# RMS-normalised gated convolution and squared-ReLU MLP layer with residual adds

A Trainium2 kernel in raw Bass, and a series of changes to it. Each change is traced through the code, then its result is given.

The kernel runs blocks of 16 weight tiles of 512 columns: 12 for the convolution input, 4 for its output, then up and down blocks of the MLP. The sync engine loads weights four tiles at a time into the two slots of `w_raw`. The scalar engine copies each tile into `w_hi`, the vector engine writes the remainder into `w_lo`, and the tensor engine makes three products per tile into each of four PSUM banks, with even and odd blocks on opposite halves of the eight. The vector engine drains the finished block while it splits tiles of the next, doing the scaling, gating, convolution taps and squared ReLU, largely through the scratch `tmp`, and the residual adds. Order between engines comes from counted semaphores such as `w_lo_ready`, `w_used`, `bank_free` and `z_ready`, and `link` makes the vector engine wait for its own instruction to finish.

## The inputs

The reference program's inputs, by name, type and shape:

~~~text
x: float32 [1, 512, 2048]
mix_norm: float32 [1, 2048]
mlp_norm: float32 [1, 2048]
mlp_w1: float32 [1, 2048, 8192]
mlp_w2: float32 [1, 8192, 2048]
conv_w_in: float32 [1, 2048, 6144]
conv_w: float32 [1, 3, 2048]
conv_w_out: float32 [1, 2048, 2048]
nsa_w_in: float32 [0, 2048, 5168]
nsa_q_gain: float32 [0, 128]
nsa_k_gain: float32 [0, 3, 128]
nsa_cmp_pos: float32 [0, 2, 32, 128]
nsa_cmp_w1: float32 [0, 2, 4096, 128]
nsa_cmp_w2: float32 [0, 2, 128, 128]
nsa_w_out: float32 [0, 2048, 2048]
pool_w: float32 [0, 4, 512, 512]
pool_scale: float32 [0, 2048]
sb_w_in: float32 [0, 2048, 6144]
sb_q_gain: float32 [0, 128]
sb_k_gain: float32 [0, 128]
sb_w_out: float32 [0, 2048, 2048]
~~~

## The kernel

This version passes the check below.

~~~python
from contextlib import ExitStack
import concourse.bass as bass
from concourse import mybir
P = 128
F32 = mybir.dt.float32
F32R = mybir.dt.float32r
ALU = mybir.AluOpType
ACT = mybir.ActivationFunctionType
AX = mybir.AxisListType
EPS = 1e-6
KT = 16
BW = 512
NT = BW // P
RING = 4
GRAN = 4
TAKE_AT = (4, 6, 8, 10)
NRAW = 2
def conv_mlp_layer(nc, x, mix_norm, mlp_norm, w1, w2, conv_w_in, conv_w, conv_w_out, out):
    S, D = x.shape
    FF = w1.shape[1]
    CW = conv_w.shape[0]
    MT = S // P
    DT = D // P
    NQ = D // BW
    NC = FF // D
    assert S == BW and DT == KT and MT == NT and CW == 3 and NQ == 4
    IN0 = 0
    OUT0 = IN0 + 3 * NQ
    MLP0 = OUT0 + NQ
    NB = MLP0 + 2 * NQ * NC
    x_v = x.rearrange("(m p) d -> p m d", p=P)
    out_v = out.rearrange("(m p) d -> p m d", p=P)
    w_in_v = conv_w_in.rearrange("(k p) n -> p k n", p=P)
    w_out_v = conv_w_out.rearrange("(k p) n -> p k n", p=P)
    w1_v = w1.rearrange("(k p) n -> p k n", p=P)
    w2_v = w2.rearrange("(k p) n -> p k n", p=P)
    with ExitStack() as ctx:
        def sb(name, shape, dt):
            return ctx.enter_context(nc.sbuf_tensor(name, shape, dt))
        def sem(name):
            return ctx.enter_context(nc.semaphore(name))
        resid = sb("resid", [P, MT, D], F32)
        h_hi = sb("h_hi", [P, DT, S], F32R)
        h_lo = sb("h_lo", [P, DT, S], F32R)
        z_hi = sb("z_hi", [P, KT, S], F32R)
        z_lo = sb("z_lo", [P, KT, S], F32R)
        w_raw = sb("w_raw", [P, NRAW, GRAN, BW], F32)
        w_hi = sb("w_hi", [P, RING, BW], F32R)
        w_lo = sb("w_lo", [P, RING, BW], F32R)
        u_pad = sb("u_pad", [P, NT, CW - 1 + S], F32)
        tmp = sb("tmp", [P, 2, S], F32)
        rstd_b = sb("rstd_b", [P, S], F32)
        ident = sb("ident", [P, P], F32)
        cols = sb("cols", [P, (2 + CW) * DT], F32)
        sumsq = sb("sumsq", [P, MT, NQ], F32)
        stat = sb("stat", [P, 5, MT], F32)
        var, root, r0, r1, rstd = (stat[:, i, :] for i in range(5))
        ones = tmp[:, 0, 0:P]
        diag = tmp[:, 1, :].rearrange("p (m t) -> p m t", t=P)
        squares = tmp[:].rearrange("p a s -> p (a s)")
        rows = u_pad[:, 0, 0:P]
        NR = (2 + CW) * DT
        ps = [ctx.enter_context(nc.psum_tensor(f"ps{i}", [P, BW], F32)) for i in range(2 * NT)]
        x_in = [sem(f"x_in{m}") for m in range(MT)]
        rows_in = [sem(f"rows_in{i}") for i in range(3)]
        raw_in = [sem(f"raw_in{i}") for i in range(NRAW)]
        w_hi_ready = sem("w_hi_ready")
        w_lo_ready = sem("w_lo_ready")
        w_used = sem("w_used")
        bank_free = sem("bank_free")
        z_ready = sem("z_ready")
        turned = sem("turned")
        h_hi_ready = sem("h_hi_ready")
        h_lo_ready = sem("h_lo_ready")
        squared = sem("squared")
        var_ready = sem("var_ready")
        root_ready = sem("root_ready")
        diag_ready = sem("diag_ready")
        spread = sem("spread")
        rstd_ready = sem("rstd_ready")
        ident0 = sem("ident0")
        ident_ready = sem("ident_ready")
        cols_turned = sem("cols_turned")
        cols_ready = sem("cols_ready")
        summed = sem("summed")
        newton = sem("newton")
        conv_step = sem("conv_step")
        relu_step = sem("relu_step")
        u_ready = sem("u_ready")
        stored = sem("stored")
        mix_gain = cols[:, 0:DT]
        mlp_gain = cols[:, DT:2 * DT]
        def bank(b, i):
            return ps[NT * (b % 2) + i]
        block = ctx.enter_context(nc.Block())
        @block.sync
        def _(sp):
            for m in range(MT):
                sp.dma_start(resid[:, m, :], x_v[:, m, :]).then_inc(x_in[m], 16)
            def load_block(b, view, k0, c0, free=True):
                for g in range(KT // GRAN):
                    tile = view[:, bass.ds(k0 + GRAN * g, GRAN), bass.ds(c0, BW)]
                    if not isinstance(b, int):
                        tile = bass.AP(tile.tensor, sp.snap(tile.offset), tile.ap)
                    if free or g >= NRAW:
                        sp.wait_ge(w_lo_ready, KT * b + GRAN * (g + 1 - NRAW))
                    sp.dma_start(w_raw[:, g % NRAW, :, :], tile).then_inc(raw_in[g % NRAW], 16)
            for q in range(NQ):
                for j, part in enumerate((1, 2, 0)):
                    load_block(IN0 + 3 * q + j, w_in_v, 0, D * part + BW * q, free=q + j > 0)
            with sp.Fori(0, NQ) as n:
                load_block(OUT0 + n, w_out_v, 0, BW * n)
            with sp.Fori(0, NC) as c:
                with sp.Fori(0, NQ) as j:
                    load_block(MLP0 + 2 * NQ * c + j, w1_v, 0, D * c + BW * j)
                with sp.Fori(0, NQ) as n:
                    load_block(MLP0 + 2 * NQ * c + NQ + n, w2_v, KT * c, BW * n)
            for n in range(NQ):
                for m in range(MT):
                    sp.wait_ge(bank_free, NT * (NB - NQ + n) + m + 1)
                    sp.dma_start(out_v[:, m, BW * n:BW * (n + 1)],
                                 resid[:, m, BW * n:BW * (n + 1)]).then_inc(stored, 16)
            sp.wait_ge(stored, 16 * NQ * MT)
        @block.gpsimd
        def _(pool):
            pool.dma_start(rows[0:DT, :], mix_norm.rearrange("(k p) -> k p", p=P)).then_inc(rows_in[0], 16)
            pool.dma_start(rows[DT:2 * DT, :], mlp_norm.rearrange("(k p) -> k p", p=P)).then_inc(rows_in[1], 16)
            pool.dma_start(rows[2 * DT:NR, :], conv_w.rearrange("j (k p) -> (j k) p", p=P)).then_inc(rows_in[2], 16)
            nc.gpsimd.memset(ident[:], 0.0).then_inc(ident0, 1)
            pool.wait_ge(ident0, 1)
            nc.gpsimd.affine_select(out=ident[:], in_=ident[:], compare_op=ALU.not_equal, fill=1.0, base=0,
                                    pattern=[[-1, P]], channel_multiplier=1).then_inc(ident_ready, 1)
        @block.scalar
        def _(act):
            def split_hi(b, k, first=False):
                if k % GRAN == 0:
                    act.wait_ge(raw_in[k // GRAN % NRAW], 16 * (b * (KT // GRAN // NRAW) + k // (GRAN * NRAW) + 1))
                if not first or k >= RING:
                    act.wait_ge(w_used, KT * b + k + 1 - RING)
                nc.scalar.activation(w_hi[:, k % RING, :], w_raw[:, k // GRAN % NRAW, k % GRAN, :],
                                     ACT.Copy).then_inc(w_hi_ready, 1)
            squares_done = [0]
            def square(m, n, width):
                if squares_done[0]:
                    act.wait_ge(squared, squares_done[0])
                squares_done[0] += 1
                at = slice(width * n, width * (n + 1))
                nc.scalar.activation(squares[:, 0:width], resid[:, m, at], ACT.Square,
                                     accum_out=sumsq[:, m, n:n + 1]).then_inc(squared, 1)
            def h_part(kk, done, gain, bk):
                act.wait_ge(turned, done)
                nc.scalar.activation(h_hi[:, kk, :], ps[bk][:], ACT.Copy,
                                     scale=gain[:, kk:kk + 1]).then_inc(h_hi_ready, 1)
            for m in range(MT - 1):
                act.wait_ge(x_in[m], 16)
                square(m, 0, D // 2)
                square(m, 1, D // 2)
            act.wait_ge(cols_ready, 1)
            for k in range(KT):
                h_part(k, k + 1, mix_gain, NT + k % NT)
                split_hi(0, k, first=True)
                if k == 2:
                    act.wait_ge(x_in[MT - 1], 16)
                    square(MT - 1, 0, D // 2)
                    square(MT - 1, 1, D // 2)
                if k == 6:
                    act.wait_ge(var_ready, 1)
                    nc.scalar.activation(root, var, ACT.Sqrt).then_inc(root_ready, 1)
            with act.Fori(1, OUT0 + 1) as b:
                for k in range(KT):
                    split_hi(b, k)
            for n in range(NQ):
                b = OUT0 + 1 + n
                last = n == NQ - 1
                for k in range(KT):
                    split_hi(b, k)
                    m = k - (6 if last else 8)
                    if 0 <= m < MT:
                        act.wait_ge(bank_free, NT * (b - 1) + m + 1)
                        square(m, n, BW)
                    j = k - (8 if last else 11)
                    if 0 <= j < NT:
                        h_part(NT * n + j, DT + NT * n + j + 1, mlp_gain, NT * ((b - 1) % 2) + j)
                    if last and k == 13:
                        act.wait_ge(var_ready, 2)
                        nc.scalar.activation(root, var, ACT.Sqrt).then_inc(root_ready, 1)
            with act.Fori(MLP0 + 1, NB) as b:
                for k in range(KT):
                    split_hi(b, k)
        @block.vector
        def _(dve):
            def link(ins, on, value):
                ins.then_inc(on, 1)
                dve.wait_ge(on, value)
            def split_lo(b, k):
                dve.wait_ge(w_hi_ready, KT * b + k + 1)
                nc.vector.tensor_tensor(w_lo[:, k % RING, :], w_raw[:, k // GRAN % NRAW, k % GRAN, :],
                                        w_hi[:, k % RING, :].bitcast(F32), ALU.subtract).then_inc(w_lo_ready, 1)
            def h_part(kk, done, gain, bk):
                dve.wait_ge(h_hi_ready, done)
                nc.vector.scalar_tensor_tensor(out=h_lo[:, kk, :], in0=ps[bk][:], scalar=gain[:, kk:kk + 1],
                                               in1=h_hi[:, kk, :].bitcast(F32), op0=ALU.mult,
                                               op1=ALU.subtract).then_inc(h_lo_ready, 1)
            def mean_square(n, parts, done):
                dve.wait_ge(squared, done)
                link(nc.vector.tensor_reduce(rstd, sumsq[:, :, 0:parts], AX.X, ALU.add), summed, n)
                nc.vector.tensor_scalar(var, rstd, 1.0 / D, EPS, ALU.mult, ALU.add).then_inc(var_ready, 1)
                nc.vector.memset(ones, 1.0)
            def rstd_diagonals(n):
                dve.wait_ge(root_ready, n)
                link(nc.vector.reciprocal(r0, root), newton, 5 * n - 4)
                link(nc.vector.tensor_tensor(r1, r0, r0, ALU.mult), newton, 5 * n - 3)
                link(nc.vector.tensor_tensor(r1, r1, var, ALU.mult), newton, 5 * n - 2)
                link(nc.vector.tensor_scalar(r1, r1, -0.5, 1.5, ALU.mult, ALU.add), newton, 5 * n - 1)
                link(nc.vector.tensor_tensor(rstd, r0, r1, ALU.mult), newton, 5 * n)
                for m in range(MT):
                    ins = nc.vector.tensor_scalar(diag[:, m, :], ident[:], rstd[:, m:m + 1], None, ALU.mult)
                ins.then_inc(diag_ready, 1)
            def rstd_copy(n):
                dve.wait_ge(spread, n)
                nc.vector.tensor_copy(rstd_b[:], ps[NT][:]).then_inc(rstd_ready, 1)
            def take_c(b, i, bk, q):
                nc.vector.tensor_tensor(u_pad[:, i, CW - 1:], bk, rstd_b[:], ALU.mult).then_inc(bank_free, 1)
            def take_v(b, i, bk, q):
                link(nc.vector.tensor_tensor(tmp[:, 0, :], bk, rstd_b[:], ALU.mult), bank_free, NT * b + (i + 1))
                link(nc.vector.tensor_tensor(u_pad[:, i, CW - 1:], u_pad[:, i, CW - 1:], tmp[:, 0, :], ALU.mult),
                     u_ready, NT * q + (i + 1))
            def split_z(value, idx, on, count, ready):
                link(nc.vector.tensor_copy(z_hi[:, bass.ds(idx, 1), :], value), on, count)
                link(nc.vector.tensor_tensor(z_lo[:, bass.ds(idx, 1), :], value,
                                             z_hi[:, bass.ds(idx, 1), :].bitcast(F32), ALU.subtract), z_ready, ready)
            def take_b(b, i, bk, q):
                done = 5 * NT * q + 5 * i
                t, y = tmp[:, 0, :], tmp[:, 1, :]
                def taps(j):
                    return cols[:, bass.ds(NT * q + ((2 + j) * DT + i), 1)]
                link(nc.vector.tensor_tensor(t, bk, rstd_b[:], ALU.mult), bank_free, NT * b + (i + 1))
                link(nc.vector.tensor_scalar(y, u_pad[:, i, 0:S], taps(0), None, ALU.mult), conv_step, done + 1)
                for j in (1, 2):
                    link(nc.vector.scalar_tensor_tensor(out=y, in0=u_pad[:, i, j:j + S], scalar=taps(j), in1=y,
                                                        op0=ALU.mult, op1=ALU.add), conv_step, done + (1 + j))
                link(nc.vector.tensor_tensor(y, y, t, ALU.mult), conv_step, done + 4)
                split_z(tmp[:, 1:2, :], NT * q + i, conv_step, done + 5, NT * q + (i + 1))
            def take_up(b, i, bk, c, j):
                done = 2 * KT * c + (2 * NT * j + 2 * i)
                link(nc.vector.tensor_tensor(tmp[:, 0, :], bk, rstd_b[:], ALU.mult), bank_free, NT * b + (i + 1))
                link(nc.vector.scalar_tensor_tensor(out=tmp[:, 1, :], in0=tmp[:, 0, :], scalar=0.0, in1=tmp[:, 0, :],
                                                    op0=ALU.max, op1=ALU.mult), relu_step, done + 1)
                split_z(tmp[:, 1:2, :], NT * j + i, relu_step, done + 2, KT * c + (NT * j + (KT + i + 1)))
            def take_resid(m, bk, n):
                at = resid[:, m, bass.ds(BW * n, BW)]
                nc.vector.tensor_tensor(at, bk, at, ALU.add).then_inc(bank_free, 1)
            def block_step(b, parity, take):
                for k in range(KT):
                    split_lo(b + 1, k)
                    if k in TAKE_AT:
                        i = TAKE_AT.index(k)
                        if i == 0:
                            dve.wait_ge(w_used, KT * (b + 1))
                        take(i, ps[NT * parity + i][:])
            dve.wait_ge(cols_turned, 1)
            nc.vector.tensor_copy(cols[:], ps[0][:, 0:NR]).then_inc(cols_ready, 1)
            nc.vector.memset(u_pad[:, :, 0:CW - 1], 0.0)
            dve.wait_ge(cols_ready, 1)
            for k in range(KT):
                h_part(k, k + 1, mix_gain, NT + k % NT)
                split_lo(0, k)
                if k == 5:
                    mean_square(1, 2, 2 * MT)
                if k == 7:
                    rstd_diagonals(1)
            rstd_copy(1)
            with dve.Fori(0, NQ // 2) as two:
                for sub in range(2):
                    for t, take in enumerate((take_c, take_v, take_b)):
                        q = 2 * two + sub
                        b = 6 * two + (3 * sub + t)
                        block_step(b, (3 * sub + t) % 2, lambda i, bk: take(b, i, bk, q))
            for n in range(NQ):
                b = OUT0 + n
                last = n == NQ - 1
                for k in range(KT):
                    split_lo(b + 1, k)
                    if k == 4:
                        dve.wait_ge(w_used, KT * (b + 1))
                    for m in range(MT):
                        if k == (4 + m // 2 if last else 4 + m):
                            take_resid(m, ps[NT * (b % 2) + m][:], n)
                    j = k - (9 if last else 12)
                    if 0 <= j < NT:
                        h_part(NT * n + j, DT + NT * n + j + 1, mlp_gain, NT * (b % 2) + j)
                    if last and k == 12:
                        mean_square(2, NQ, 2 * MT + MT * NQ)
                    if last and k == 13:
                        rstd_diagonals(2)
            rstd_copy(2)
            def up_pair(c, half):
                for sub in range(2):
                    j = 2 * half + sub
                    b = 2 * NQ * c + (2 * half + (MLP0 + sub))
                    block_step(b, sub, lambda i, bk: take_up(b, i, bk, c, j))
            def down_step(c, n, sub):
                b = 2 * NQ * c + (n + (MLP0 + NQ))
                block_step(b, sub, lambda i, bk: take_resid(i, bk, n))
            def down_pair(c, half):
                for sub in range(2):
                    down_step(c, 2 * half + sub, sub)
            with dve.Fori(0, NC - 1) as c:
                with dve.Fori(0, NQ // 2) as half:
                    up_pair(c, half)
                with dve.Fori(0, NQ // 2) as half:
                    down_pair(c, half)
            with dve.Fori(0, NQ // 2) as half:
                up_pair(NC - 1, half)
            down_pair(NC - 1, 0)
            down_step(NC - 1, NQ - 2, 0)
            dve.wait_ge(w_used, KT * NB)
            for m in range(MT):
                take_resid(m, ps[NT + m][:], NQ - 1)
        @block.tensor
        def _(pe):
            def turn(kk, bk):
                for m in range(MT):
                    mm = nc.tensor.transpose(ps[bk][:, P * m:P * (m + 1)], resid[:, m, P * kk:P * (kk + 1)], ident[:])
                mm.then_inc(turned, 1)
            def spread_rstd(n):
                pe.wait_ge(diag_ready, n)
                for m in range(MT):
                    mm = nc.tensor.matmul(ps[NT][:, P * m:P * (m + 1)], ones, diag[:, m, :], start=True, stop=True)
                mm.then_inc(spread, 1)
            def products(b, k, parity, act_moving):
                pe.wait_ge(w_lo_ready, KT * b + (k + 1))
                for i in range(NT):
                    part = slice(P * i, P * (i + 1))
                    o = ps[NT * parity + i][:]
                    whi, wlo = w_hi[:, k % RING, :], w_lo[:, k % RING, :]
                    if act_moving:
                        pairs = ((wlo[:, part], h_hi[:, k, :]), (whi[:, part], h_lo[:, k, :]),
                                 (whi[:, part], h_hi[:, k, :]))
                    else:
                        pairs = ((z_lo[:, k, part], whi), (z_hi[:, k, part], wlo), (z_hi[:, k, part], whi))
                    for j, (stationary, moving) in enumerate(pairs):
                        mm = nc.tensor.matmul(o, stationary, moving, start=(k == 0 and j == 0),
                                              stop=(k == KT - 1 and j == 2))
                mm.then_inc(w_used, 1)
            def banks_free(b):
                pe.wait_ge(bank_free, NT * (b - 1))
            def whole_block(b, parity, act_moving):
                banks_free(b)
                for k in range(KT):
                    products(b, k, parity, act_moving)
            for s in rows_in:
                pe.wait_ge(s, 16)
            pe.wait_ge(ident_ready, 1)
            nc.tensor.transpose(ps[0][:, 0:NR], rows[0:NR, :], ident[0:NR, 0:NR]).then_inc(cols_turned, 1)
            for m in range(MT):
                pe.wait_ge(x_in[m], 16)
            for k in range(3):
                turn(k, NT + k)
            pe.wait_ge(cols_ready, 1)
            for k in range(KT):
                pe.wait_ge(h_lo_ready, k + 1)
                products(0, k, 0, True)
                if k + 3 < KT:
                    turn(k + 3, NT + (k + 3) % NT)
                if k == KT - 2:
                    spread_rstd(1)
            pe.wait_ge(rstd_ready, 1)
            for k in range(KT):
                products(1, k, 1, True)
            with pe.Fori(1, OUT0 // 2) as two:
                for sub in range(2):
                    whole_block(2 * two + sub, sub, True)
            for n in range(NQ):
                b = OUT0 + n
                banks_free(b)
                if n > 1:
                    pe.wait_ge(h_lo_ready, DT + NT * (n - 1))
                for k in range(KT):
                    if n == 0:
                        pe.wait_ge(z_ready, k + 1)
                    if n > 0 and k == 8:
                        pe.wait_ge(bank_free, NT * b)
                        for j in range(NT):
                            turn(NT * (n - 1) + j, NT * ((b - 1) % 2) + j)
                    products(b, k, b % 2, False)
            pe.wait_ge(h_lo_ready, DT + NT * (NQ - 1))
            banks_free(MLP0)
            for k in range(KT):
                if k == 6:
                    pe.wait_ge(bank_free, NT * MLP0)
                    for j in range(NT):
                        turn(NT * (NQ - 1) + j, NT + j)
                pe.wait_ge(h_lo_ready, DT + k + 1)
                products(MLP0, k, 0, True)
                if k == KT - 2:
                    spread_rstd(2)
            pe.wait_ge(rstd_ready, 2)
            whole_block(MLP0 + 1, 1, True)
            def up_half(c, half):
                for sub in range(2):
                    whole_block(2 * NQ * c + (2 * half + (MLP0 + sub)), sub, True)
            def down_half(c, half):
                for sub in range(2):
                    b = 2 * NQ * c + (2 * half + (MLP0 + NQ + sub))
                    banks_free(b)
                    for k in range(KT):
                        if sub == 0:
                            pe.wait_ge(z_ready, KT * (c + 1) + (k + 1))
                        products(b, k, sub, False)
            up_half(0, 1)
            with pe.Fori(0, NC - 1) as c:
                with pe.Fori(0, NQ // 2) as half:
                    down_half(c, half)
                with pe.Fori(0, NQ // 2) as half:
                    up_half(c + 1, half)
            with pe.Fori(0, NQ // 2) as half:
                down_half(NC - 1, half)
_INS = ['x', 'mix_norm', 'mlp_norm', 'mlp_w1', 'mlp_w2', 'conv_w_in', 'conv_w', 'conv_w_out']
def kernel(**inputs):
    import numpy as _np
    import concourse.bacc as _bacc
    from concourse import mybir as _mybir
    from concourse.bass_utils import run_bass_kernel_spmd as _run
    nc = _bacc.Bacc("TRN2", target_bir_lowering=False, num_devices=1)
    arrays, args = {}, []
    for name in _INS:
        a = _np.ascontiguousarray(inputs[name])[0]
        arrays[f"in_{name}"] = a
        args.append(nc.dram_tensor(f"in_{name}", a.shape, _mybir.dt.from_np(a.dtype), kind="ExternalInput").ap())
    shape = inputs['x'].shape
    out = nc.dram_tensor("out", shape[1:], _mybir.dt.float32, kind="ExternalOutput").ap()
    conv_mlp_layer(nc, *args, out)
    r = _run(nc, [arrays], core_ids=[0])
    return r.results[0]["out"].reshape(shape)
~~~

## The check

Each version is built for the chip and then run in the instruction-level simulator with its race detector on. The run must end, and the outputs must be finite and agree with the reference within bounds. A version can fail by a data race (a PSUM bank conflict among them), a semaphore race, a deadlock, NaN or inf, wrong values, a read of memory that it has not written, or a refusal by the build. The simulator fills memory that was never written with NaN and refuses most reads of bytes that still belong to an earlier tile.

## Change 1, to the kernel above

~~~diff
--- before.py
+++ after.py
@@ -99,15 +99,17 @@
                 sp.dma_start(resid[:, m, :], x_v[:, m, :]).then_inc(x_in[m], 16)
             def load_block(b, view, k0, c0, free=True):
                 for g in range(KT // GRAN):
-                    tile = view[:, bass.ds(k0 + GRAN * g, GRAN), bass.ds(c0, BW)]
-                    if not isinstance(b, int):
-                        tile = bass.AP(tile.tensor, sp.snap(tile.offset), tile.ap)
                     if free or g >= NRAW:
                         sp.wait_ge(w_lo_ready, KT * b + GRAN * (g + 1 - NRAW))
-                    sp.dma_start(w_raw[:, g % NRAW, :, :], tile).then_inc(raw_in[g % NRAW], 16)
-            for q in range(NQ):
+                        sp.wait_ge(raw_in[g % NRAW], 16)
+                    sp.dma_start(w_raw[:, g % NRAW, :, :],
+                                 view[:, bass.ds(k0 + GRAN * g, GRAN), bass.ds(c0, BW)]).then_inc(raw_in[g % NRAW], 16)
+            def load_cvb(q, free=True):
                 for j, part in enumerate((1, 2, 0)):
-                    load_block(IN0 + 3 * q + j, w_in_v, 0, D * part + BW * q, free=q + j > 0)
+                    load_block(IN0 + 3 * q + j, w_in_v, 0, D * part + BW * q, free or j > 0)
+            load_cvb(0, free=False)
+            with sp.Fori(1, NQ) as q:
+                load_cvb(q)
             with sp.Fori(0, NQ) as n:
                 load_block(OUT0 + n, w_out_v, 0, BW * n)
             with sp.Fori(0, NC) as c:
@@ -139,11 +141,7 @@
                     act.wait_ge(w_used, KT * b + k + 1 - RING)
                 nc.scalar.activation(w_hi[:, k % RING, :], w_raw[:, k // GRAN % NRAW, k % GRAN, :],
                                      ACT.Copy).then_inc(w_hi_ready, 1)
-            squares_done = [0]
             def square(m, n, width):
-                if squares_done[0]:
-                    act.wait_ge(squared, squares_done[0])
-                squares_done[0] += 1
                 at = slice(width * n, width * (n + 1))
                 nc.scalar.activation(squares[:, 0:width], resid[:, m, at], ACT.Square,
                                      accum_out=sumsq[:, m, n:n + 1]).then_inc(squared, 1)
@@ -223,30 +221,31 @@
                 nc.vector.tensor_tensor(u_pad[:, i, CW - 1:], bk, rstd_b[:], ALU.mult).then_inc(bank_free, 1)
             def take_v(b, i, bk, q):
                 link(nc.vector.tensor_tensor(tmp[:, 0, :], bk, rstd_b[:], ALU.mult), bank_free, NT * b + (i + 1))
-                link(nc.vector.tensor_tensor(u_pad[:, i, CW - 1:], u_pad[:, i, CW - 1:], tmp[:, 0, :], ALU.mult),
-                     u_ready, NT * q + (i + 1))
-            def split_z(value, idx, on, count, ready):
+                nc.vector.tensor_tensor(u_pad[:, i, CW - 1:], u_pad[:, i, CW - 1:], tmp[:, 0, :],
+                                        ALU.mult).then_inc(u_ready, 1)
+            def split_z(value, idx, on, count):
                 link(nc.vector.tensor_copy(z_hi[:, bass.ds(idx, 1), :], value), on, count)
-                link(nc.vector.tensor_tensor(z_lo[:, bass.ds(idx, 1), :], value,
-                                             z_hi[:, bass.ds(idx, 1), :].bitcast(F32), ALU.subtract), z_ready, ready)
+                nc.vector.tensor_tensor(z_lo[:, bass.ds(idx, 1), :], value, z_hi[:, bass.ds(idx, 1), :].bitcast(F32),
+                                        ALU.subtract).then_inc(z_ready, 1)
             def take_b(b, i, bk, q):
                 done = 5 * NT * q + 5 * i
                 t, y = tmp[:, 0, :], tmp[:, 1, :]
                 def taps(j):
                     return cols[:, bass.ds(NT * q + ((2 + j) * DT + i), 1)]
+                dve.wait_ge(u_ready, NT * q + (i + 1))
                 link(nc.vector.tensor_tensor(t, bk, rstd_b[:], ALU.mult), bank_free, NT * b + (i + 1))
                 link(nc.vector.tensor_scalar(y, u_pad[:, i, 0:S], taps(0), None, ALU.mult), conv_step, done + 1)
                 for j in (1, 2):
                     link(nc.vector.scalar_tensor_tensor(out=y, in0=u_pad[:, i, j:j + S], scalar=taps(j), in1=y,
                                                         op0=ALU.mult, op1=ALU.add), conv_step, done + (1 + j))
                 link(nc.vector.tensor_tensor(y, y, t, ALU.mult), conv_step, done + 4)
-                split_z(tmp[:, 1:2, :], NT * q + i, conv_step, done + 5, NT * q + (i + 1))
+                split_z(tmp[:, 1:2, :], NT * q + i, conv_step, done + 5)
             def take_up(b, i, bk, c, j):
                 done = 2 * KT * c + (2 * NT * j + 2 * i)
                 link(nc.vector.tensor_tensor(tmp[:, 0, :], bk, rstd_b[:], ALU.mult), bank_free, NT * b + (i + 1))
                 link(nc.vector.scalar_tensor_tensor(out=tmp[:, 1, :], in0=tmp[:, 0, :], scalar=0.0, in1=tmp[:, 0, :],
                                                     op0=ALU.max, op1=ALU.mult), relu_step, done + 1)
-                split_z(tmp[:, 1:2, :], NT * j + i, relu_step, done + 2, KT * c + (NT * j + (KT + i + 1)))
+                split_z(tmp[:, 1:2, :], NT * j + i, relu_step, done + 2)
             def take_resid(m, bk, n):
                 at = resid[:, m, bass.ds(BW * n, BW)]
                 nc.vector.tensor_tensor(at, bk, at, ALU.add).then_inc(bank_free, 1)
~~~

The change rolls most `conv_w_in` loads into a loop, replaces `sp.snap` with a `raw_in` wait, drops the wait in `square` and those closing `take_v` and `split_z`, and adds a `u_ready` wait to `take_b`. Two things are to be checked: whether consecutive `square` writes to `squares` are ordered without a wait on `squared`, and whether the remaining vector waits order every reuse of `u_pad` and `tmp`.

The scalar block starts with `act.wait_ge(x_in[m], 16)` for `m = 0` and then two `square` calls of width 1024. `squares` is `tmp` flattened to 1024 columns, so each call writes all of it. The only count that shows the first call complete is `squared`, and the scalar engine no longer waits on it. Issue order does not give completion, so the second write to `tmp` meets the first unfinished: a data race. `sumsq` takes each sum in its own column, and nothing reads `squares`, so no value that is used is lost here; the detector's rule is what breaks.

On the vector engine, `take_b` waits for `NT * q + (i + 1)` on `u_ready`, which covers its reads of `u_pad`. `tmp` is not covered. The last multiply of `take_v` reads `tmp[:, 0, :]` and nothing waits for it before the next `take_v` of the block writes that row.

That second fault is met later. The first `take_v` belongs to block 1 and needs its products finished, while the two squares need only the first tile of `x`.

Verdict: it fails with a data race.

Result: the version failed with a data race.

~~~text
RaceCondition: Single-core race (core 0)
WRITE(tmp) without proper synchronization with prior op WRITE(tmp) which is Activation instruction #1, but this WRITE is only synchronized with Activation instructions through #0.
Prior Instruction I-427 : ACT Activation wait:S[x_in0]>=16 out=[dt.float32@tmp_set:[[1024, 128], [1, 1024]], dt.float32@sumsq_set:[[16, 128], [1, 1]]] in=[dt.float32@resid_set:[[8192, 128], [1, 1024]], 0, 1, 0] func=ActivationFunctionType.Square  update:S[squared]++1
Current Instruction I-428 : ACT Activation out=[dt.float32@tmp_set:[[1024, 128], [1, 1024]], dt.float32@sumsq_set+1:[[16, 128], [1, 1]]] in=[dt.float32@resid_set+1024:[[8192, 128], [1, 1024]], 0, 1, 0] func=ActivationFunctionType.Square  update:S[squared]++1
~~~

## Change 2, to the kernel above

~~~diff
--- before.py
+++ after.py
@@ -13,7 +13,7 @@
 NT = BW // P
 RING = 4
 GRAN = 4
-TAKE_AT = (4, 6, 8, 10)
+TAKE_AT = (4, 7, 10, 13)
 NRAW = 2
 def conv_mlp_layer(nc, x, mix_norm, mlp_norm, w1, w2, conv_w_in, conv_w, conv_w_out, out):
     S, D = x.shape
@@ -63,10 +63,12 @@
         ps = [ctx.enter_context(nc.psum_tensor(f"ps{i}", [P, BW], F32)) for i in range(2 * NT)]
         x_in = [sem(f"x_in{m}") for m in range(MT)]
         rows_in = [sem(f"rows_in{i}") for i in range(3)]
+        first_in = [sem(f"first_in{k}") for k in range(GRAN)]
         raw_in = [sem(f"raw_in{i}") for i in range(NRAW)]
         w_hi_ready = sem("w_hi_ready")
         w_lo_ready = sem("w_lo_ready")
         w_used = sem("w_used")
+        last_tile = sem("last_tile")
         bank_free = sem("bank_free")
         z_ready = sem("z_ready")
         turned = sem("turned")
@@ -99,6 +101,10 @@
                 sp.dma_start(resid[:, m, :], x_v[:, m, :]).then_inc(x_in[m], 16)
             def load_block(b, view, k0, c0, free=True):
                 for g in range(KT // GRAN):
+                    if not free and g == 0:
+                        for k in range(GRAN):
+                            sp.dma_start(w_raw[:, 0, k, :], view[:, k, c0:c0 + BW]).then_inc(first_in[k], 16)
+                        continue
                     tile = view[:, bass.ds(k0 + GRAN * g, GRAN), bass.ds(c0, BW)]
                     if not isinstance(b, int):
                         tile = bass.AP(tile.tensor, sp.snap(tile.offset), tile.ap)
@@ -123,9 +129,6 @@
             sp.wait_ge(stored, 16 * NQ * MT)
         @block.gpsimd
         def _(pool):
-            pool.dma_start(rows[0:DT, :], mix_norm.rearrange("(k p) -> k p", p=P)).then_inc(rows_in[0], 16)
-            pool.dma_start(rows[DT:2 * DT, :], mlp_norm.rearrange("(k p) -> k p", p=P)).then_inc(rows_in[1], 16)
-            pool.dma_start(rows[2 * DT:NR, :], conv_w.rearrange("j (k p) -> (j k) p", p=P)).then_inc(rows_in[2], 16)
             nc.gpsimd.memset(ident[:], 0.0).then_inc(ident0, 1)
             pool.wait_ge(ident0, 1)
             nc.gpsimd.affine_select(out=ident[:], in_=ident[:], compare_op=ALU.not_equal, fill=1.0, base=0,
@@ -133,8 +136,11 @@
         @block.scalar
         def _(act):
             def split_hi(b, k, first=False):
-                if k % GRAN == 0:
-                    act.wait_ge(raw_in[k // GRAN % NRAW], 16 * (b * (KT // GRAN // NRAW) + k // (GRAN * NRAW) + 1))
+                if first and k < GRAN:
+                    act.wait_ge(first_in[k], 16)
+                elif k % GRAN == 0:
+                    slot = k // GRAN % NRAW
+                    act.wait_ge(raw_in[slot], 16 * (b * (KT // GRAN // NRAW) + (k // (GRAN * NRAW) + (slot > 0))))
                 if not first or k >= RING:
                     act.wait_ge(w_used, KT * b + k + 1 - RING)
                 nc.scalar.activation(w_hi[:, k % RING, :], w_raw[:, k // GRAN % NRAW, k % GRAN, :],
@@ -151,6 +157,9 @@
                 act.wait_ge(turned, done)
                 nc.scalar.activation(h_hi[:, kk, :], ps[bk][:], ACT.Copy,
                                      scale=gain[:, kk:kk + 1]).then_inc(h_hi_ready, 1)
+            act.dma_start(rows[0:DT, :], mix_norm.rearrange("(k p) -> k p", p=P)).then_inc(rows_in[0], 16)
+            act.dma_start(rows[DT:2 * DT, :], mlp_norm.rearrange("(k p) -> k p", p=P)).then_inc(rows_in[1], 16)
+            act.dma_start(rows[2 * DT:NR, :], conv_w.rearrange("j (k p) -> (j k) p", p=P)).then_inc(rows_in[2], 16)
             for m in range(MT - 1):
                 act.wait_ge(x_in[m], 16)
                 square(m, 0, D // 2)
@@ -314,20 +323,34 @@
                 up_pair(NC - 1, half)
             down_pair(NC - 1, 0)
             down_step(NC - 1, NQ - 2, 0)
-            dve.wait_ge(w_used, KT * NB)
             for m in range(MT):
+                dve.wait_ge(last_tile, m + 1)
                 take_resid(m, ps[NT + m][:], NQ - 1)
         @block.tensor
         def _(pe):
+            def turn_tile(kk, bk, m):
+                return nc.tensor.transpose(ps[bk][:, P * m:P * (m + 1)], resid[:, m, P * kk:P * (kk + 1)], ident[:])
             def turn(kk, bk):
                 for m in range(MT):
-                    mm = nc.tensor.transpose(ps[bk][:, P * m:P * (m + 1)], resid[:, m, P * kk:P * (kk + 1)], ident[:])
+                    mm = turn_tile(kk, bk, m)
                 mm.then_inc(turned, 1)
             def spread_rstd(n):
                 pe.wait_ge(diag_ready, n)
                 for m in range(MT):
                     mm = nc.tensor.matmul(ps[NT][:, P * m:P * (m + 1)], ones, diag[:, m, :], start=True, stop=True)
                 mm.then_inc(spread, 1)
+            def tile_products(k, i, parity, act_moving):
+                part = slice(P * i, P * (i + 1))
+                whi, wlo = w_hi[:, k % RING, :], w_lo[:, k % RING, :]
+                if act_moving:
+                    pairs = ((wlo[:, part], h_hi[:, k, :]), (whi[:, part], h_lo[:, k, :]),
+                             (whi[:, part], h_hi[:, k, :]))
+                else:
+                    pairs = ((z_lo[:, k, part], whi), (z_hi[:, k, part], wlo), (z_hi[:, k, part], whi))
+                for j, (stationary, moving) in enumerate(pairs):
+                    mm = nc.tensor.matmul(ps[NT * parity + i][:], stationary, moving, start=(k == 0 and j == 0),
+                                          stop=(k == KT - 1 and j == 2))
+                return mm
             def products(b, k, parity, act_moving):
                 pe.wait_ge(w_lo_ready, KT * b + (k + 1))
                 for i in range(NT):
@@ -361,8 +384,8 @@
             for k in range(KT):
                 pe.wait_ge(h_lo_ready, k + 1)
                 products(0, k, 0, True)
-                if k + 3 < KT:
-                    turn(k + 3, NT + (k + 3) % NT)
+                if k + NT < KT:
+                    turn(k + NT, NT + k % NT)
                 if k == KT - 2:
                     spread_rstd(1)
             pe.wait_ge(rstd_ready, 1)
@@ -414,8 +437,16 @@
                     down_half(c, half)
                 with pe.Fori(0, NQ // 2) as half:
                     up_half(c + 1, half)
-            with pe.Fori(0, NQ // 2) as half:
-                down_half(NC - 1, half)
+            down_half(NC - 1, 0)
+            whole_block(NB - 2, 0, False)
+            banks_free(NB - 1)
+            for k in range(KT - RING):
+                products(NB - 1, k, 1, False)
+            pe.wait_ge(w_lo_ready, KT * NB)
+            for i in range(NT):
+                for k in range(KT - RING, KT):
+                    mm = tile_products(k, i, 1, False)
+                mm.then_inc(last_tile, 1)
 _INS = ['x', 'mix_norm', 'mlp_norm', 'mlp_w1', 'mlp_w2', 'conv_w_in', 'conv_w', 'conv_w_out']
 def kernel(**inputs):
     import numpy as _np
~~~

The change respaces `TAKE_AT`, splits the first weight load over `first_in`, moves the `rows` loads to the scalar queue, shifts the early `turn` schedule and finishes the last block bank by bank. Two things are to be checked: whether every `kk` gets a `turn` into its bank before `h_part` reads it, and whether each `last_tile` increment follows all products of its bank.

Before its first products the tensor engine runs `for k in range(3)`, which turns `kk` 0, 1 and 2 into `ps[4]`, `ps[5]` and `ps[6]`. In the loop it now runs `turn(k + NT, NT + k % NT)`, so `k = 0` turns `kk` 4, and `kk` 3 is turned nowhere. The scalar engine's `h_part(3, 4, mix_gain, 7)` waits for `turned` to reach 4. Three early turns and `turn(4, 4)` supply that count, yet none wrote `ps[7]`. Its first writer is `turn(7, 7)`, after `products(0, 3, 0, True)`, before which the tensor engine waits for `h_lo_ready` at 4 and so for this very `h_part`. The activation reads a bank that was never written.

A second fault lies behind it: `turned` reaches 15 in this phase, while `h_part(15, ...)` waits for 16. The read of `ps[7]` comes twelve steps sooner.

The tail holds. For each bank, tiles 0 to 11 are issued before tiles 12 to 15, whose last matmul raises `last_tile`, and the Trainium skill's page "TensorE: Matmul & The Clock Gate" says matmuls complete in program order.

Verdict: it reads memory that it has not written, or goes out of bounds.

Result: the version read memory that it had not written, or went out of bounds.

~~~text
RuntimeError: Attempt to read data for psum tensor ps7 (id: 8) accessed memory that's uninitialized
~~~

## Change 3, to the kernel above

~~~diff
--- before.py
+++ after.py
@@ -223,12 +223,12 @@
                 nc.vector.tensor_tensor(u_pad[:, i, CW - 1:], bk, rstd_b[:], ALU.mult).then_inc(bank_free, 1)
             def take_v(b, i, bk, q):
                 link(nc.vector.tensor_tensor(tmp[:, 0, :], bk, rstd_b[:], ALU.mult), bank_free, NT * b + (i + 1))
-                link(nc.vector.tensor_tensor(u_pad[:, i, CW - 1:], u_pad[:, i, CW - 1:], tmp[:, 0, :], ALU.mult),
-                     u_ready, NT * q + (i + 1))
-            def split_z(value, idx, on, count, ready):
+                nc.vector.tensor_tensor(u_pad[:, i, CW - 1:], u_pad[:, i, CW - 1:], tmp[:, 0, :],
+                                        ALU.mult).then_inc(u_ready, 1)
+            def split_z(value, idx, on, count):
                 link(nc.vector.tensor_copy(z_hi[:, bass.ds(idx, 1), :], value), on, count)
-                link(nc.vector.tensor_tensor(z_lo[:, bass.ds(idx, 1), :], value,
-                                             z_hi[:, bass.ds(idx, 1), :].bitcast(F32), ALU.subtract), z_ready, ready)
+                nc.vector.tensor_tensor(z_lo[:, bass.ds(idx, 1), :], value, z_hi[:, bass.ds(idx, 1), :].bitcast(F32),
+                                        ALU.subtract).then_inc(z_ready, 1)
             def take_b(b, i, bk, q):
                 done = 5 * NT * q + 5 * i
                 t, y = tmp[:, 0, :], tmp[:, 1, :]
@@ -240,13 +240,13 @@
                     link(nc.vector.scalar_tensor_tensor(out=y, in0=u_pad[:, i, j:j + S], scalar=taps(j), in1=y,
                                                         op0=ALU.mult, op1=ALU.add), conv_step, done + (1 + j))
                 link(nc.vector.tensor_tensor(y, y, t, ALU.mult), conv_step, done + 4)
-                split_z(tmp[:, 1:2, :], NT * q + i, conv_step, done + 5, NT * q + (i + 1))
+                split_z(tmp[:, 1:2, :], NT * q + i, conv_step, done + 5)
             def take_up(b, i, bk, c, j):
                 done = 2 * KT * c + (2 * NT * j + 2 * i)
                 link(nc.vector.tensor_tensor(tmp[:, 0, :], bk, rstd_b[:], ALU.mult), bank_free, NT * b + (i + 1))
                 link(nc.vector.scalar_tensor_tensor(out=tmp[:, 1, :], in0=tmp[:, 0, :], scalar=0.0, in1=tmp[:, 0, :],
                                                     op0=ALU.max, op1=ALU.mult), relu_step, done + 1)
-                split_z(tmp[:, 1:2, :], NT * j + i, relu_step, done + 2, KT * c + (NT * j + (KT + i + 1)))
+                split_z(tmp[:, 1:2, :], NT * j + i, relu_step, done + 2)
             def take_resid(m, bk, n):
                 at = resid[:, m, bass.ds(BW * n, BW)]
                 nc.vector.tensor_tensor(at, bk, at, ALU.add).then_inc(bank_free, 1)
~~~

The change keeps the increments of `u_ready` and `z_ready` in `take_v` and `split_z` but removes the vector engine's own waits on them. Two things are to be checked: whether the reads of `u_pad` in `take_b` are ordered after the last write by `take_v`, and whether the `z_lo` subtraction has finished reading `tmp[:, 1, :]` before the next take writes it.

`take_b` begins with a multiply linked on `bank_free`. It is issued after every multiply of `take_v` on the same in-order engine, so its completed count places the reads of `u_pad` after those writes. The same link stands between a `z_lo` subtraction and the next write to `tmp[:, 1, :]`, in `take_b` and in `take_up`. Both places hold.

`tmp[:, 0, :]` is different. In block 1, `take_v` for `i = 0` runs at `k = 4`: it writes that row, waits for `bank_free` at 5, then multiplies it into `u_pad` with no wait. `split_lo` follows for `k` 5 and 6. The latter waits for `w_hi_ready` at 39, whose producer waited for `w_used` at 35, which rests on the split of tile 2, issued before this take. Then `take_v` for `i = 1` overwrites the row. No wait covers the multiply's read, so this is a data race.

The Trainium skill's page "VectorE: DVE Perf Modes" says that in its measurements one intervening operation removed even a stale read after write. Two stand here, so harm on a chip is unlikely; the detector's rule is what breaks.

Verdict: it fails with a data race.

Result: the version failed with a data race.

~~~text
RaceCondition: Single-core race (core 0)
WRITE(tmp) without proper synchronization with prior op READ(tmp) which is DVE instruction #74, but this WRITE is only synchronized with DVE instructions through #73.
Prior Instruction I-1040 : DVE TensorTensor wait:S[bank_free]>=R[DVE_tmp_1037] out=[dt.float32@u_pad_set+2:[[2056, 128], [1, 512]]] in=[dt.float32@u_pad_set+2:[[2056, 128], [1, 512]], dt.float32@tmp_set:[[1024, 128], [1, 512]]] op=AluOpType.mult  update:S[u_ready]++1
Current Instruction I-1049 : DVE TensorTensor out=[dt.float32@tmp_set:[[1024, 128], [1, 512]]] in=[dt.float32@ps5_set:[[512, 128], [1, 512]], dt.float32@rstd_b_set:[[512, 128], [1, 512]]] op=AluOpType.mult  update:S[bank_free]++1
~~~

## Change 4, to the kernel above

~~~diff
--- before.py
+++ after.py
@@ -99,15 +99,17 @@
                 sp.dma_start(resid[:, m, :], x_v[:, m, :]).then_inc(x_in[m], 16)
             def load_block(b, view, k0, c0, free=True):
                 for g in range(KT // GRAN):
-                    tile = view[:, bass.ds(k0 + GRAN * g, GRAN), bass.ds(c0, BW)]
-                    if not isinstance(b, int):
-                        tile = bass.AP(tile.tensor, sp.snap(tile.offset), tile.ap)
                     if free or g >= NRAW:
                         sp.wait_ge(w_lo_ready, KT * b + GRAN * (g + 1 - NRAW))
-                    sp.dma_start(w_raw[:, g % NRAW, :, :], tile).then_inc(raw_in[g % NRAW], 16)
-            for q in range(NQ):
+                        sp.wait_ge(raw_in[g % NRAW], 16)
+                    sp.dma_start(w_raw[:, g % NRAW, :, :],
+                                 view[:, bass.ds(k0 + GRAN * g, GRAN), bass.ds(c0, BW)]).then_inc(raw_in[g % NRAW], 16)
+            def load_cvb(q, free=True):
                 for j, part in enumerate((1, 2, 0)):
-                    load_block(IN0 + 3 * q + j, w_in_v, 0, D * part + BW * q, free=q + j > 0)
+                    load_block(IN0 + 3 * q + j, w_in_v, 0, D * part + BW * q, free or j > 0)
+            load_cvb(0, free=False)
+            with sp.Fori(1, NQ) as q:
+                load_cvb(q)
             with sp.Fori(0, NQ) as n:
                 load_block(OUT0 + n, w_out_v, 0, BW * n)
             with sp.Fori(0, NC) as c:
~~~

The change rolls the `conv_w_in` loads after the first group into a loop, passes load offsets without `sp.snap`, and adds a wait for 16 on `raw_in` before each guarded load. Two things are to be checked: whether each load into a `w_raw` slot follows that slot's earlier load and its last reader, and whether offsets and wait values built from loop registers are right in every iteration.

`w_raw` has two slots, and group `g` refills the slot filled two groups earlier. That group's last tile raises `w_lo_ready` to `KT * b + GRAN * (g - 1)`, exactly the value waited for. For block 3, group 0 it is 44: block 2, tile 11, gives 32 + 12. `split_lo` had waited for `w_hi_ready`, and `split_hi` for the load's full `raw_in` count, so this one wait puts the new load after the old load and both readers. The added wait for 16 on `raw_in` follows it and is already met by the slot's first load. Groups 0 and 1 of block 0 load unguarded into fresh slots.

`load_cvb(0, free=False)` covers blocks 0 to 2 with constants. The loop runs `q` = 1, 2, 3, and `3 * q + j` gives blocks 3 to 11, all guarded. The columns start at `D * part + BW * q` and end by `3 * D`. Offsets and wait values are expressions of the loop registers, lowered to register arithmetic for the instruction that uses them, as `bass.ds(BW * n, BW)` in `take_resid` already is for the down blocks with no snap, so each trip gets its own. Every load is ordered and addressed correctly.

Verdict: it passes the check.

Result: the version passed the check.

## Change 5, on top of change 4

~~~diff
--- before.py
+++ after.py
@@ -100,8 +100,8 @@
             def load_block(b, view, k0, c0, free=True):
                 for g in range(KT // GRAN):
                     if free or g >= NRAW:
+                        sp.wait_ge(raw_in[g % NRAW], 16)
                         sp.wait_ge(w_lo_ready, KT * b + GRAN * (g + 1 - NRAW))
-                        sp.wait_ge(raw_in[g % NRAW], 16)
                     sp.dma_start(w_raw[:, g % NRAW, :, :],
                                  view[:, bass.ds(k0 + GRAN * g, GRAN), bass.ds(c0, BW)]).then_inc(raw_in[g % NRAW], 16)
             def load_cvb(q, free=True):
@@ -225,30 +225,31 @@
                 nc.vector.tensor_tensor(u_pad[:, i, CW - 1:], bk, rstd_b[:], ALU.mult).then_inc(bank_free, 1)
             def take_v(b, i, bk, q):
                 link(nc.vector.tensor_tensor(tmp[:, 0, :], bk, rstd_b[:], ALU.mult), bank_free, NT * b + (i + 1))
-                link(nc.vector.tensor_tensor(u_pad[:, i, CW - 1:], u_pad[:, i, CW - 1:], tmp[:, 0, :], ALU.mult),
-                     u_ready, NT * q + (i + 1))
-            def split_z(value, idx, on, count, ready):
+                nc.vector.tensor_tensor(u_pad[:, i, CW - 1:], u_pad[:, i, CW - 1:], tmp[:, 0, :],
+                                        ALU.mult).then_inc(u_ready, 1)
+            def split_z(value, idx, on, count):
                 link(nc.vector.tensor_copy(z_hi[:, bass.ds(idx, 1), :], value), on, count)
-                link(nc.vector.tensor_tensor(z_lo[:, bass.ds(idx, 1), :], value,
-                                             z_hi[:, bass.ds(idx, 1), :].bitcast(F32), ALU.subtract), z_ready, ready)
+                nc.vector.tensor_tensor(z_lo[:, bass.ds(idx, 1), :], value, z_hi[:, bass.ds(idx, 1), :].bitcast(F32),
+                                        ALU.subtract).then_inc(z_ready, 1)
             def take_b(b, i, bk, q):
                 done = 5 * NT * q + 5 * i
                 t, y = tmp[:, 0, :], tmp[:, 1, :]
                 def taps(j):
                     return cols[:, bass.ds(NT * q + ((2 + j) * DT + i), 1)]
+                dve.wait_ge(u_ready, NT * q + (i + 1))
                 link(nc.vector.tensor_tensor(t, bk, rstd_b[:], ALU.mult), bank_free, NT * b + (i + 1))
                 link(nc.vector.tensor_scalar(y, u_pad[:, i, 0:S], taps(0), None, ALU.mult), conv_step, done + 1)
                 for j in (1, 2):
                     link(nc.vector.scalar_tensor_tensor(out=y, in0=u_pad[:, i, j:j + S], scalar=taps(j), in1=y,
                                                         op0=ALU.mult, op1=ALU.add), conv_step, done + (1 + j))
                 link(nc.vector.tensor_tensor(y, y, t, ALU.mult), conv_step, done + 4)
-                split_z(tmp[:, 1:2, :], NT * q + i, conv_step, done + 5, NT * q + (i + 1))
+                split_z(tmp[:, 1:2, :], NT * q + i, conv_step, done + 5)
             def take_up(b, i, bk, c, j):
                 done = 2 * KT * c + (2 * NT * j + 2 * i)
                 link(nc.vector.tensor_tensor(tmp[:, 0, :], bk, rstd_b[:], ALU.mult), bank_free, NT * b + (i + 1))
                 link(nc.vector.scalar_tensor_tensor(out=tmp[:, 1, :], in0=tmp[:, 0, :], scalar=0.0, in1=tmp[:, 0, :],
                                                     op0=ALU.max, op1=ALU.mult), relu_step, done + 1)
-                split_z(tmp[:, 1:2, :], NT * j + i, relu_step, done + 2, KT * c + (NT * j + (KT + i + 1)))
+                split_z(tmp[:, 1:2, :], NT * j + i, relu_step, done + 2)
             def take_resid(m, bk, n):
                 at = resid[:, m, bass.ds(BW * n, BW)]
                 nc.vector.tensor_tensor(at, bk, at, ALU.add).then_inc(bank_free, 1)
~~~

The change puts the `raw_in` wait before the `w_lo_ready` wait in `load_block`, drops the waits closing `take_v` and `split_z`, and adds a `u_ready` wait to `take_b`. Two things are to be checked: whether the `raw_in` wait is sound where an earlier load may still be raising that semaphore, and whether the remaining vector waits order every reuse of `u_pad` and `tmp`.

Each load adds 16 to its slot's `raw_in`, and the wait value is a constant 16. The slot's second load waits for the whole first one. Later loads find the count at 16 or more, whatever a running load has added. The next line waits on `w_lo_ready` for the slot's last split, and that split rests on `split_hi`, which waited for the full load. The order of loads holds.

`take_b` waits for `NT * q + (i + 1)` on `u_ready`, so `u_pad` is covered. For `tmp`, take block 1. `take_v` for `i = 0` writes `tmp[:, 0, :]`, waits for `bank_free` at 5, and multiplies the row into `u_pad` with only an increment of `u_ready`. Two `split_lo` calls follow; their waits on `w_hi_ready` lead back to splits issued before this take. `take_v` for `i = 1` then writes `tmp[:, 0, :]`. The latest vector instruction known complete is the earlier write of that row, not the multiply that reads it. The overwrite races with that read.

On a chip two vector operations separate the pair, so the detector's rule is what breaks.

Verdict: it fails with a data race.

Result: the version failed with a data race.

~~~text
RaceCondition: Single-core race (core 0)
WRITE(tmp) without proper synchronization with prior op READ(tmp) which is DVE instruction #74, but this WRITE is only synchronized with DVE instructions through #73.
Prior Instruction I-1111 : DVE TensorTensor wait:S[bank_free]>=R[DVE_tmp_1108] out=[dt.float32@u_pad_set+2:[[2056, 128], [1, 512]]] in=[dt.float32@u_pad_set+2:[[2056, 128], [1, 512]], dt.float32@tmp_set:[[1024, 128], [1, 512]]] op=AluOpType.mult  update:S[u_ready]++1
Current Instruction I-1120 : DVE TensorTensor out=[dt.float32@tmp_set:[[1024, 128], [1, 512]]] in=[dt.float32@ps5_set:[[512, 128], [1, 512]], dt.float32@rstd_b_set:[[512, 128], [1, 512]]] op=AluOpType.mult  update:S[bank_free]++1
~~~
